# A change to a kernel

A Trainium2 kernel in Tile. Each change is traced through the code before it is run; then its result is given, and at the end why.

## The inputs

From the reference program:

~~~python
D_MODEL = 1024
BATCH = 1
SEQ = 256
DEPTH = 2
GRID_W = 64
CTX_LEN = 256
HEAD_DIM = 64
NA_HEADS = 8
NA_WIDTH = NA_HEADS * HEAD_DIM
NA_WIN_ROWS = 8
NA_WIN_COLS = 16
NA_QBLOCK_COLS = 16
NA_KBLOCK_COLS = 2 * NA_WIN_COLS
LRU_WIDTH = D_MODEL // 2
LRU_BLOCKS = 8
LRU_BLOCK = LRU_WIDTH // LRU_BLOCKS
LRU_CONV_W = 4
LRU_C = 8.0
MIX_WIDTH = NA_WIDTH + LRU_WIDTH
MIX_IN_WIDTH = 3 * NA_WIDTH + 2 * LRU_WIDTH
FNET_GROUPS = 4
N_EXPERTS = 16
N_EXPERT_GROUPS = 4
EXPERTS_PER_GROUP = N_EXPERTS // N_EXPERT_GROUPS
TOP_K = 2
D_FF_EXPERT = 512
N_EVEN_LAYERS = (DEPTH + 1) // 2
N_ODD_LAYERS = DEPTH // 2
RMS_EPS = 1e-6
MASK_VALUE = -1e30
kernel_name = "hybrid_na_rglru_fnet_grouped_moe"
~~~

The reference program's inputs, by name, type and shape:

~~~text
x: float32 [1, 256, 1024]
c: float32 [1, 1024]
ctx: float32 [1, 256, 1024]
c_ctx: float32 [1024]
ada_w: float32 [2, 1024, 6144]
ada_b: float32 [2, 6144]
norm_mix: float32 [2, 1024]
norm_ffn: float32 [2, 1024]
mix_w_in: float32 [1, 1024, 2560]
mix_w_out: float32 [1, 1024, 1024]
na_q_norm: float32 [1, 64]
na_k_norm: float32 [1, 64]
na_rpb: float32 [1, 8, 15, 31]
lru_conv_w: float32 [1, 4, 512]
lru_conv_b: float32 [1, 512]
lru_gate_r_w: float32 [1, 2, 8, 64, 64]
lru_gate_r_b: float32 [1, 2, 512]
lru_gate_i_w: float32 [1, 2, 8, 64, 64]
lru_gate_i_b: float32 [1, 2, 512]
lru_lambda: float32 [1, 2, 512]
fnet_w_out: float32 [1, 1024, 1024]
router_w: float32 [1024, 16]
router_bias: float32 [16]
moe_w_gate: float32 [2, 16, 1024, 512]
moe_w_up: float32 [2, 16, 1024, 512]
moe_w_down: float32 [2, 16, 512, 1024]
~~~

## The kernel

This version passes the check below. Parts that the changes do not touch are left out, as marked.

~~~python
from collections import deque
from contextlib import ExitStack, nullcontext
import concourse.bass as bass
import concourse.tile as tile
from concourse import mybir
from concourse._compat import with_exitstack
F32 = mybir.dt.float32
F32R = mybir.dt.float32r
BF16 = mybir.dt.bfloat16
I32 = mybir.dt.int32
AF = mybir.ActivationFunctionType
ALU = mybir.AluOpType
AX = mybir.AxisListType
D = 1024
T = 256
NH = 8
NE = 16
CAP = 64
EPS = 1e-6
NEG = 1e30
# ... lines 21 to 37 stand in the diff
W_V = ('01001010', '00001321', '22220000')
HALVES = (0, 512, 1024)
CUTS = (0, 256, 512, 768, 1024)
class Chunk:
    def __init__(self, stream, name, src, by_cols=False):
        self.stream = stream
        self.name = name
        self.by_cols = by_cols
        self.src = [src[i] for i in range(2)]
        self.n = src.shape[2]
# ... lines 48 to 51 left out
    def __getitem__(self, index):
        _, k, *cols = index
# ... lines 54 to 61 left out
    def used(self, k):
        if (k + 1) % self.n == 0:
            self.done(k // self.n)
    def keep(self, i):
        return self.stream.where.pop((self.name, i))[0]
class Stream:
    def __init__(self, nc, pool, n):
        self.nc = nc
        self.pool = pool
        self.free = deque(range(n))
        self.items = deque()
        self.where = {}
        self.chunks = {}
# ... lines 75 to 77 left out
    def add(self, items):
        for it in items:
            self.items.extend([(it, 0), (it, 1)] if isinstance(it, Chunk) else [it])
# ... lines 81 to 98 left out
    def get(self, name):
        return self.chunks[name]
# ... lines 101 to 127 left out
):
    nc = tc.nc
    ve, ac, te, gp = nc.vector, nc.scalar, nc.tensor, nc.gpsimd
    ENG = {"v": ve, "g": gp}
    const = ctx.enter_context(tc.tile_pool(name="const", bufs=1))
    slots = ctx.enter_context(tc.tile_pool(name="slots", bufs=1))
    data = ctx.enter_context(tc.tile_pool(name="data", bufs=1))
    tiny = ctx.enter_context(tc.tile_pool(name="tiny", bufs=1))
    ps = ctx.enter_context(tc.tile_pool(name="ps", bufs=4, space=bass.MemoryType.PSUM))
    def acc(name="acc"):
        return ps.tile([128, 512], F32, tag="acc", name=name)
    def wps(name="w"):
        return ps.tile([128, 512], F32, tag="w", name=name, bufs=3)
    def gps(name="g"):
        return ps.tile([128, 512], F32, tag="g", name=name, bufs=1)
    def buf(name, tag, size, bufs):
        return data.tile([128, size], F32, tag=tag, name=name, bufs=bufs)
    def t8k(name):
        return buf(name, "t8k", 2048, 2)
    def t4k(name):
        return buf(name, "t4k", 1024, 4)
    def t2k(name):
        return buf(name, "t2k", 520, 4)
    def t1k(name):
        return buf(name, "t1k", 256, 2)
    def a8(name, shape):
        return data.tile(shape, F32, tag="a8", name=name)
    def b8(name, shape):
        return data.tile(shape, F32, tag="b8", name=name)
    def tn(shape, name, dt=F32, bufs=1):
        return tiny.tile(shape, dt, tag=name, name=name, bufs=bufs)
    st = Stream(nc, slots, NSLOT)
    def ada_item(l, j):
        return st.chunk(("a", l, j), ada_w[l, j])
    def win_item(i):
        return st.chunk(("win", i), w_in[i])
    def exp_items(l):
        order = [(n, p) for p in range(NE // 2) for n in "gud"]
        if l == 1:
            order[-6:] = [(n, p) for ns in ("gu", "d") for p in (6, 7) for n in ns]
        r = []
        for n, p in order:
            pair = [st.chunk((n, l, e), {"g": moe_g, "u": moe_u, "d": moe_d}[n][l, e], n == "d")
                    for e in (2 * p, 2 * p + 1)]
            if (l, n, p) == (1, "d", 7):
# ... lines 173 to 180 stand in the diff
    smA = data.tile([94, 128], F32, tag="t1k", name="smA", bufs=2)
    smB = data.tile([96, 128], F32, tag="t1k", name="smB", bufs=2)
    cst = const.tile([128, 352], F32, name="cst")
    rw = const.tile([128, 8, 32], F32, name="rw")
    rb = const.tile([128, NE], F32, name="rb")
    nc.sync.dma_start(out=smA, in_=small[0:94, :])
    nc.sync.dma_start(out=smB, in_=small[94:190, :])
    nc.sync.dma_start(out=cst, in_=consts)
    ident = cst[:, 0:128]
    ones = cst[:, 128:256]
    iota1 = cst[:, 256:320]
    ties = cst[:, 320:336].rearrange("p (a b) -> p a b", a=4)
    pick = cst[:, 336:352]
    xt = data.tile([128, 2, D], F32, tag="x", name="xt")
    xc = b8("xc", [128, 2, D])
# ... lines 196 to 210 left out
    for tb in range(2):
        nc.sync.dma_start(out=xt[:, tb], in_=x_in[tb * 128:(tb + 1) * 128, :])
    for tb in range(2):
# ... lines 214 to 227 left out
    g_ffn = [cols[:, 32:40], cols[:, 40:48]]
# ... lines 229 to 235 left out
    ada_b = [cols[:, 94:142], cols[:, 142:190]]
    sc32 = const.tile([128, 8, 32], F32, name="sc32")
# ... lines 238 to 240 left out
    ve.tensor_scalar(qn8, qn, 0.125, None, op0=ALU.mult)
    eps = const.tile([128, 1], F32, name="eps")
    ve.memset(eps, EPS)
    junk = const.tile([128, 1], F32, name="junk")
    cnt = const.tile([128, 2, 128], BF16, name="cnt")
    before = t1k("before")[:, 0:128]
# ... lines 247 to 249 left out
    modc = [const.tile([128, 48], F32, name=f"modc{l}") for l in range(2)]
    modx = const.tile([128, 16], F32, name="modx")
    a_col = {}
    def table(f, dep):
        return ac.activation(junk, dep, f, scale=0.0, bias=eps)
    def ada_te(l, parts, with_ctx=False, ps_=gps, after=None, used=None, late=False):
        p = ps_("gv")
        m = 32 * len(parts)
        for k in range(8):
            for q, (W, c, _) in enumerate(parts):
                te.matmul(out=p[32 * q:32 * q + 32, 0:128], lhsT=sc32[:, k, :], rhs=W[:, k, c:c + 128],
                          start=(k == 0), stop=(k == 7))
            if used:
                used(k)
        r = t1k("gvr")
        with tc.issue_after(after.ins) if after else nullcontext():
            ac.activation(r[0:m, 0:128], p[0:m, 0:128], AF.Copy)
        def turn():
            te.transpose(p[:, 128:128 + m], r[0:m, 0:128], ident[0:m, 0:m])
            return finish
        def finish():
            q = 0
            while q < len(parts):
                o, n = parts[q][2], 1
                while q + n < len(parts) and parts[q + n][2] == o + n:
                    n += 1
                for first, dst in ((128, modc[l]), (129, modx))[:2 if with_ctx else 1]:
                    e = first + 32 * (q + n - 1) + 1
# ... lines 278 to 286 stand in the diff
            yield
        second = ada_te(l, [(W, q * 128, 4 * j + q) for q in range(4)], ps_=wps, used=W.used, late=True)
# ... lines 289 to 308 stand in the diff
        eng.tensor_tensor(dst_l, src, dst_h.bitcast(F32), op=ALU.subtract)
    def split_w(W, eng=gp):
        t = t4k("wp").bitcast(F32R)
        h, lo = t[:, 0:512], t[:, 512:1024]
        with tc.high_priority(PRI):
            split(h, W, lo, eng)
        return h, lo
    def mm3(p, lhs, rhs, start, stop):
        te.matmul(out=p, lhsT=lhs[0], rhs=rhs[0], start=start, stop=False)
        te.matmul(out=p, lhsT=lhs[0], rhs=rhs[1], start=False, stop=False)
        te.matmul(out=p, lhsT=lhs[1], rhs=rhs[0], start=False, stop=stop)
    def scale_col(name, mod, o, gain, s=slice(0, 8)):
        if name not in a_col:
            a_col[name] = const.tile([128, 8], F32, name=name)
        ve.scalar_tensor_tensor(a_col[name][:, s], mod[:, o + s.start:o + s.stop], 1.0, gain[:, s],
                                op0=ALU.add, op1=ALU.mult)
        return a_col[name]
    def gate_rows(l, o):
        dg = t4k("dg")
        dv = dg.rearrange("p (k c) -> p k c", k=8)
        gp.tensor_tensor(dv, ident[:, None, :].to_broadcast([128, 8, 128]),
                         modc[l][:, o:o + 8, None].to_broadcast([128, 8, 128]), op=ALU.mult)
        g = data.tile([128, D], F32, tag="gate", name="gate")
        for h in range(2):
            p = wps("gb")
            te.matmul(out=p, lhsT=ones, rhs=dg[:, h * 512:(h + 1) * 512], start=True, stop=True)
            ac.activation(g[:, h * 512:(h + 1) * 512], p, AF.Copy)
        return g
    def rms_scale(src, dst, tb):
        ss = tn([128, 1], "ss", bufs=2)
        jk = t2k("jk")[:, 0:512].bitcast(BF16)
        ac.activation(jk, src[:, tb], AF.Square, accum_out=ss)
        rs = tn([128, 1], "rs", bufs=2)
        ac.activation(rs, ss, AF.Sqrt, scale=1.0 / D, bias=eps)
        ve.reciprocal(rs, rs)
        return ve.tensor_scalar(dst[:, tb], src[:, tb], rs, None, op0=ALU.mult)
    class Task:
        def __init__(self, *gens):
            self.gens = deque(gens)
        def __call__(self, n=1):
            while n > 0 and self.gens:
                if next(self.gens[0], self) is self:
                    self.gens.popleft()
                else:
                    n -= 1
            return not self.gens
# ... lines 355 to 359 left out
        ac.activation(z, z, AF.Exp, scale=-1.0)
# ... lines 361 to 365 left out
        ve.tensor_scalar(den, z, 2.0, None, op0=ALU.add)
        ve.reciprocal(den, den)
        s1 = tn([128, 8], "sp3")
        ve.tensor_tensor(s1, z, den, op=ALU.mult)
        s2 = tn([128, 8], "sp4")
        ve.tensor_tensor(s2, s1, s1, op=ALU.mult)
# ... lines 372 to 376 left out
        ve.tensor_tensor(pl, pl, s1, op=ALU.mult)
        ve.scalar_tensor_tensor(pl, pl, 2.0, neg, op0=ALU.mult, op1=ALU.add)
        ve.tensor_scalar(spm8, pl, -8.0, None, op0=ALU.mult)
        ve.tensor_scalar(sp4, pl, 4.0, None, op0=ALU.mult)
# ... lines 381 to 383 left out
    xn = a8("xn", [128, 2, D])
    for tb in range(2):
        rms_scale(xt, xn, tb)
    for tb in range(2):
        rms_scale(xc, xc, tb)
    def transposed(k):
        p = wps("tp")
# ... lines 391 to 411 left out
    def channels(p, w, n, k):
        for b in range(4):
            c = slice(b * 128, (b + 1) * 128)
            first, last = (True, True) if n == 512 else (b % 2 == 0, b % 2 == 1)
            mm3(p[b], (w[0][:, c], w[1][:, c]), (hH[k][:, 0:n], hL[k][:, 0:n]), k == 0 and first, k == 7 and last)
    xp = [acc("xb") for _ in range(4)]
# ... lines 418 to 420 left out
    for u in range(len(units0) + 1):
        if u < len(units0):
            ks = units0[u]
            ada_first(ks)
            tp = {k: transposed(k) for k in ks}
# ... lines 426 to 430 left out
        if u:
            for k in units0[u - 1]:
                channels(xp, wx.pop(k), 512, k)
    s_bg = [a_s[0].keep(i) for i in range(2)]
    s_kq = [a_s[2].keep(i) for i in range(2)]
    bg = [st.tile(s, "bg") for s in s_bg]
    bias_t = [t[:, 0:1536].rearrange("p (h m c) -> p h m c", h=4, m=6) for t in bg]
    gw = [t[:, 1536:2048].rearrange("p (d b j) -> p d b j", d=2, b=4) for t in bg]
    for g in range(2):
        nc.sync.dma_start(out=gw[g], in_=gate_w[:, g])
    named = {"K": [win_item(WK)], "G": [win_item(WGB)], "V": [win_item(WV)],
             "B": [(bias_t[i], na_bias[:, 4 * i:4 * i + 4]) for i in range(2)],
             "o": [st.chunk(("wo", 1), w_out[1])], "p": [st.chunk(("wo", 0), w_out[0])]}
    ada = iter(ADA)
# ... lines 445 to 454 stand in the diff
            c.done(i)
    kT, qg = (st.tile(s, "kq") for s in s_kq)
    kr = [qg[:, 512 * t:512 * t + 512] for t in range(4)]
    kT = kT.rearrange("p (h t) -> p h t", h=4)
    qT = qg[:, 0:1024].rearrange("p (h t) -> p h t", h=4)
    gTf = qg[:, 1024:2048]
    gT = gTf.rearrange("p (b t) -> p b t", b=4)
    xcT = a8("xcT", [128, 4, 512])
    xvs = []
    for cb in range(4):
        xv = t2k("xb").rearrange("p (s t) -> p s t", s=2)
        gp.memset(xv[:, :, 0:2], 0.0)
        gp.memset(xv[:, :, 258:260], 0.0)
        ac.activation(xv[:, :, 2:258], xp[cb].rearrange("p (s t) -> p s t", s=2), AF.Copy)
        xvs.append(xv)
    def convolution():
        for cb in range(4):
# ... lines 472 to 493 left out
    def head_norm(ps_, dstT, gain):
        n = len(ps_)
        ss = tn([128, 4, 8], "hs", bufs=2)
# ... lines 497 to 514 left out
    yl = data.tile([128, D], F32, tag="gate", name="yl")
    yv = yl.rearrange("p (b t) -> p b t", b=4)
    class Recurrence:
        def __init__(self, d):
            self.d = d
        def gates(self):
# ... lines 521 to 525 left out
                    p = wps("gp")
# ... lines 527 to 532 left out
        def scan(self):
# ... lines 534 to 542 left out
            for cb in range(4):
# ... lines 544 to 546 left out
                ac.activation(R[:, cb], R[:, cb], AF.Sqrt)
                yield
            for cb in range(4):
                ve.scalar_tensor_tensor(A[:, cb], A[:, cb], 1.0, R[:, cb], op0=ALU.add, op1=ALU.mult)
                ve.tensor_scalar(R[:, cb], t2[cb][:, 0:512], -1.0, 1.0, op0=ALU.mult, op1=ALU.add)
                gp.tensor_tensor(I[:, cb], I[:, cb], A[:, cb], op=ALU.mult)
                yield
            for cb in range(4):
                h = A[:, cb]
                if d == 0:
                    ve.tensor_tensor_scan(h[:, 256:512], R[:, cb, 256:512], I[:, cb, 256:512], 0.0,
                                          op0=ALU.mult, op1=ALU.add)
                    ve.tensor_tensor_scan(yv[:, cb], R[:, cb, 0:256], I[:, cb, 0:256], h[:, 511:512],
                                          op0=ALU.mult, op1=ALU.add)
                else:
                    ve.tensor_tensor_scan(h[:, ::-1], R[:, cb, ::-1], I[:, cb, ::-1], 0.0, op0=ALU.mult, op1=ALU.add)
# ... lines 563 to 569 stand in the diff
    scan = [Task(r.scan()) for r in rec]
    side = Task(*[ada_step(*a) for a in ADA])
    qp = [acc("qp") for _ in range(2)]
    for n, _ in enumerate(gemm(st.get(("win", WQ)), lambda w, k: rows(qp, w, 2, k), EQ)):
        conv(1)
        side(int(W_Q[n]))
# ... lines 576 to 578 left out
    qr = [t2k("qr")[:, 0:512] for _ in range(2)]
    evacuate(qp, qr)
    side(1)
    kp = [acc("kp") for _ in range(4)]
    for n, _ in enumerate(gemm(st.get(("win", WK)), lambda w, k: rows(kp, w, 4, k), EK)):
        gates[0](int(W_K[1][n]))
        scan[0](int(W_K[2][n]))
# ... lines 586 to 592 left out
    for n, _ in enumerate(gemm(st.get(("win", WGB)), lambda w, k: channels(gbp, w, 256, k), EG)):
# ... lines 594 to 599 left out
    scan[0](99)
# ... lines 601 to 603 left out
    vp = [acc("vp") for _ in range(4)]
    for n, _ in enumerate(gemm(st.get(("win", WV)), lambda w, k: rows(vp, w, 4, k), EV)):
# ... lines 606 to 608 left out
        gates[1](int(W_V[2][n]))
        scan[1](int(W_V[1][n]))
        if n == 6:
            ac.activation(gTf, gTf, AF.Gelu_apprx_tanh)
        if n % 4 == 3:
# ... lines 614 to 620 stand in the diff
    catH = t8k("catH").bitcast(F32R).rearrange("p (b t) -> p b t", b=8)
    catL = t8k("catL").bitcast(F32R).rearrange("p (b t) -> p b t", b=8)
    def cat_rec():
        for b in range(4):
            gp.tensor_tensor(yv[:, b], gT[:, b], yv[:, b], op=ALU.mult)
            split(catH[:, 4 + b], yv[:, b], catL[:, 4 + b], gp)
            yield
    units = [(h + i, tb) for h in range(0, NH, 2) for tb in range(2) for i in range(2)]
    s_of, P_of, PT_of = {}, {}, {}
    def scores(us):
        for u in us:
            s_of[u] = wps("s")
# ... lines 633 to 638 left out
    def softmax(u):
        h, tb = units[u]
# ... lines 641 to 644 left out
        ve.tensor_reduce(mx, s, axis=AX.X, op=ALU.max, negate=True)
        P = t2k("P")[:, 0:512]
        sm = tn([128, 1], "sm", bufs=4)
        ac.activation(P, s, AF.Exp, bias=mx, accum_out=sm)
# ... lines 649 to 652 left out
        ve.tensor_scalar(P, P, sm, None, op0=ALU.mult)
    def probs_t(u):
        h, tb = units[u]
        if tb == 0:
            PT_of[h] = t4k("PT").rearrange("p (c t) -> p c t", c=4)
        P, _ = P_of.pop(u)
# ... lines 659 to 669 left out
    def attention():
        n = len(units)
        for u in range(n + 4):
            if u < n and u % 2 == 0:
                scores((u, u + 1))
            if u == n - 1:
                for s in s_kq:
                    st.give(s)
            if 0 <= u - 1 < n:
                softmax(u - 1)
                if u % 8 == 0:
                    st.give(s_bg[u // 8 - 1])
# ... lines 682 to 685 left out
            if u >= 4 and (u - 4) % 4 == 3:
                weighted(units[u - 4][0] - 1)
            yield
    def add_gated(p, gate, tb, c, eng=ve):
        n = c.stop - c.start
# ... lines 691 to 699 stand in the diff
            if h:
# ... lines 701 to 786 stand in the diff
            d = buf("cmp", "gva", 512, 1)[:, 0:128].rearrange("p (n a b) -> p n a b", a=4, b=4)[:, 0:n]
            ve.tensor_tensor(d, val[:, :, None, :].to_broadcast([128, n, 4, 4]),
                             val[:, :, :, None].to_broadcast([128, n, 4, 4]), op=ALU.subtract)
            ve.tensor_tensor(d, d, ties[:, None].to_broadcast([128, n, 4, 4]), op=ALU.is_gt)
            r = tn([128, n, 4], name)
            ve.reduce_sum(r.rearrange("p n c -> p (n c)"), d.rearrange("p n c i -> p (n c) i"), axis=AX.X)
# ... lines 793 to 795 left out
        top = tn([128, 8, 4], "top")
        ve.scalar_tensor_tensor(top, pe, 2.0, sv, op0=ALU.is_lt, op1=ALU.mult)
        gs = tn([128, 2, 4], "gs")
        ve.reduce_sum(gs.rearrange("p t g -> p (t g)"), top, axis=AX.X)
        pg = place(gs, 2, "pg")
        ing = tn([128, 8], "ing")
        ve.tensor_scalar(ing, pg.rearrange("p t g -> p (t g)"), 0.0, None, op0=ALU.is_equal)
        oh = tn([128, 2, NE], "oh", BF16)
        ve.scalar_tensor_tensor(oh.rearrange("p t (g e) -> p (t g) e", e=4), pe, 2.0,
                                ing[:, :, None].to_broadcast([128, 8, 4]), op0=ALU.is_lt, op1=ALU.mult)
        rk = wps("rk")
        te.matmul(out=rk[:, 0:32], lhsT=cnt[:, 0], rhs=oh.rearrange("p t e -> p (t e)"), start=True, stop=False)
# ... lines 808 to 837 stand in the diff
                    yield xg
# ... lines 839 to 869 stand in the diff
                for h in range(2):
                    for n, y in enumerate((yH, yL)):
                        te.matmul(out=yacc[tb * 2 + h], lhsT=ST[:, tb * 128:(tb + 1) * 128], rhs=y[:, h * 512:(h + 1) * 512],
                                  start=(p == 0 and n == 0), stop=(n == 1 and p == (6 if store else 7)))
        def finish(c, yH, yL, ST):
            n = c.stop - c.start
            w = wps("z")
            z = [w[:, tb * n:tb * n + n] for tb in range(2)]
            for tb in range(2):
                for i, y in enumerate((yH, yL)):
                    te.matmul(out=z[tb], lhsT=ST[:, tb * 128:(tb + 1) * 128], rhs=y[:, c], start=(i == 0), stop=(i == 1))
            for tb in range(2):
                add_gated(z[tb], gate, tb, c)
                (nc.sync, nc.scalar)[tb].dma_start(out=out[tb * 128:(tb + 1) * 128, c], in_=xt[:, tb, c])
        def up(p, xg):
            i0 = 2 * (p % 2)
            gu = [wps("g"), wps("u")]
            for n, q in zip("gu", gu):
                W = [st.get((n, l, 2 * p + i)) for i in range(2)]
# ... lines 889 to 897 left out
            w = gps("st")
# ... lines 899 to 906 left out
            w = gps("at")
# ... lines 908 to 912 left out
        def down(p, aT, gcol, ST, between=()):
            last = store and p == 7
            yH = t4k("yH").bitcast(F32R)
            yL = t4k("yL").bitcast(F32R)
            W = [st.get(("d", l, 2 * p + i)) for i in range(2)]
# ... lines 918 to 920 left out
            for n, c in enumerate(cs):
# ... lines 922 to 930 left out
                elif last:
                    finish(cs[n - 1], yH, yL, ST)
                if c.stop % 512 == 0:
                    for i in range(2):
                        W[i].done(c.start // 512)
            if last:
                finish(cs[-1], yH, yL, ST)
            return p, yH, yL, ST
        with tc.manual_schedule(engines={mybir.EngineType.PE}):
            for p in range(6 if store else 8):
                if p == 2:
                    scatter(*pend)
                    pend = None
# ... lines 944 to 954 stand in the diff
                    nxt = gather(p // 2 + 1)
                if p < 6 and not pend:
                    xg_ = next(nxt)
                act_t = transposed_act(u[1])
                if pend:
                    scatter(*pend, (1,))
                    if p < 6:
                        xg_ = next(nxt)
# ... lines 963 to 971 stand in the diff
                u6 = up(6, xg)
                scatter(*pend)
                t6 = transposed_act(u6[1])
                u7 = up(7, xg)
                t7 = []
                pend = down(6, t6, *u6[2:], between=[lambda: t7.append(transposed_act(u7[1]))])
                def others():
                    scatter(*pend)
                    for i in (0, 2, 1, 3):
                        add_gated(yacc[i], gate, i // 2, slice(i % 2 * 512, i % 2 * 512 + 512), gp)
# ... lines 982 to 984 left out
        return yacc, gate
    def overflow(l, ci, over, xh, xl, a2, b2, gate):
        n = nc.values_load(ci[0:1, 0:1], min_val=0, max_val=T)
        with tc.If(n > CAP):
            h2T = t8k("oh").rearrange("p (k t) -> p k t", k=8)
# ... lines 990 to 1001 left out
            for e in range(NE):
                for f in range(4):
                    fs = slice(f * 128, (f + 1) * 128)
                    p = wps("og")
                    for j, src in enumerate((moe_g, moe_u)):
                        W = t4k("ow").rearrange("p (k f) -> p k f", k=8)
                        for i in range(2):
                            nc.gpsimd.dma_start(out=W[:, 4 * i:4 * i + 4], in_=src[l, e, i, :, :, fs])
                        for k in range(8):
                            te.matmul(out=p[:, j * 256:(j + 1) * 256], lhsT=W[:, k], rhs=h2T[:, k], start=(k == 0), stop=(k == 7))
                    a = t1k("oa")
                    ac.activation(a, p[:, 0:256], AF.Silu)
                    ve.tensor_tensor(a, a, p[:, 256:512], op=ALU.mult)
                    for h in range(2):
                        c = slice(h * 512, (h + 1) * 512)
                        Wd = t2k("owd")[:, 0:512]
                        nc.gpsimd.dma_start(out=Wd, in_=moe_d[l, e, h, :, f])
                        for tb in range(2):
                            y = wps("oy")
                            te.matmul(out=y, lhsT=a[:, tb * 128:(tb + 1) * 128], rhs=Wd, start=True, stop=True)
# ... lines 1022 to 1055 stand in the diff
        for b in range(2):
            k = dict(start=(b == 0), stop=(b == 1))
            te.matmul(out=q3, lhsT=dt[:, b, 129:257], rhs=Yg[:, :, b, 129:256], **k)
            te.matmul(out=c3, lhsT=dt[:, b, 0:128], rhs=Yg[:, :, b, 0:129], **k)
            te.matmul(out=n3[0:32], lhsT=dt[:, b, 128:160], rhs=Yg[:, :, b, 0:129], **k)
        qs = t2k("qs")[:, 0:254].rearrange("p (g t) -> p g t", g=2)
        ac.activation(qs, q3, AF.Copy)
        fm = [t2k("fm")[:, 0:512].rearrange("p (g t) -> p g t", g=2) for _ in range(2)]
        for i, (first, second) in enumerate(((ALU.subtract, ALU.add), (ALU.add, ALU.subtract))):
            f = fm[i]
            ac.activation(f[:, :, 0:129:128], c3[:, :, 0:129:128], AF.Copy)
            ve.tensor_tensor(f[:, :, 1:128], c3[:, :, 1:128], qs, op=first)
            ve.tensor_tensor(f[:, :, 255:128:-1], c3[:, :, 1:128], qs, op=second)
# ... lines 1069 to 1081 stand in the diff
    import numpy as np
    f = np.float32
    r = {}
    r["x_in"] = np.asarray(x)[0]
    r["ctx_in"] = np.asarray(ctx)[0]
    r["ada_w"] = np.asarray(ada_w).reshape(2, 2, 4, 128, 12, 512).transpose(0, 4, 1, 3, 2, 5)
    r["w_in"] = np.asarray(mix_w_in)[0].reshape(2, 4, 128, 5, 512).transpose(3, 0, 2, 1, 4)
    r["w_out"] = np.asarray(mix_w_out)[0].reshape(2, 2, 2, 128, D).transpose(0, 1, 3, 2, 4)
    order = np.concatenate([np.arange(129), np.arange(255, 128, -1)])
    r["fnet_w"] = np.asarray(fnet_w_out)[0].reshape(4, 256, D)[:, order]
    r["fnet_w"] = r["fnet_w"].reshape(2, 2, 2, 128, D).transpose(0, 1, 3, 2, 4)
    r["moe_g"] = np.asarray(moe_w_gate).reshape(2, NE, 2, 4, 128, 512).transpose(0, 1, 2, 4, 3, 5)
    r["moe_u"] = np.asarray(moe_w_up).reshape(2, NE, 2, 4, 128, 512).transpose(0, 1, 2, 4, 3, 5)
    r["moe_d"] = np.asarray(moe_w_down).reshape(2, NE, 4, 128, 2, 512).transpose(0, 1, 4, 3, 2, 5)
    cc = np.stack([np.asarray(c)[0].reshape(8, 128), np.asarray(c_ctx).reshape(8, 128)], axis=1).reshape(16, 128)
# ... lines 1097 to 1122 left out
    cst = np.zeros((128, 352), f)
# ... lines 1124 to 1149 left out
~~~

## The check

Each version is built for the chip and then run in the instruction-level simulator with its race detector on. The run must end, and the outputs must be finite and agree with the reference within bounds. A version can fail by a data race, a semaphore race, a deadlock, NaN or inf, wrong values, a read of memory that it has not written, or a refusal by the build. The simulator fills memory that was never written with NaN and refuses most reads of bytes that still belong to an earlier tile. Tile gives a tile its slot at its first write; tiles of one tag take their slots in the order in which the code first writes them, while other ready work may be reordered; a deadlock over slots is found when the kernel is built. The race detector takes semaphore waits and drains, with what follows from them, as order. Queue order serves between TensorE's matmuls and transposes, except in the row-tile case below; on another engine it does not order a compute instruction's write after an earlier compute instruction's read, whatever the distance. It also counts as data races, when nothing orders them, two engines on one PSUM bank and 32-partition quadrant, reads included; two matmuls from different row tiles of one tiling mode into one bank and quadrant; and two Pool instructions in which different Q7 cores both read or both write the same 16 partitions, the cores being counted from each operand's start partition. A wait on an engine's compute instruction covers its earlier compute instructions. Most reads of SBUF or PSUM bytes last written under another tensor's name are refused, padding included.

## Change 1, to the kernel above

~~~diff
--- before.py
+++ after.py
@@ -21,17 +21,17 @@
 NSLOT = 16
 PRI = 50
 LOW = 60
-ADA = [(0, 4), (0, 5), (0, 6), (0, 7), (0, 8), (0, 9), (1, 0), (1, 2), (1, 1), (1, 3), (1, 6)]
-FILL0 = [[(0, 10), (0, 11)], [(1, 4), (1, 5)], []]
-FILL1 = [[(1, 10), (1, 11)], [], []]
-BESIDE = [(1, j) for j in (7, 8, 9)]
-ORDER = 'aaKaaBaGaaVaaapoa'
+ADA = [(0, 4), (0, 5), (0, 6), (0, 7), (0, 8), (0, 9), (1, 0), (1, 2), (1, 1), (1, 3), (1, 6), (1, 7), (1, 4)]
+FILL0 = [(0, 10), (0, 11), (1, 5)]
+FILL1 = [(1, 10), (1, 11)]
+BESIDE = [(1, 8), (1, 9)]
+ORDER = 'aaKaaBaGaaVaaaapoaa'
 EK = 'gvggvggv'
 EQ = 'gggggggg'
 EG = 'vgvgvgvg'
 EV = 'ggvggvgg'
 EO = 'ggvggvggvggvggvg'
-EF = 'vvggggvggvvggvgg'
+EF = 'gggvggvggvggvggv'
 W_Q = '11101010'
 W_K = ('00100010', '22220000', '00001222')
 W_G = ('00010000', '22221000')
@@ -173,8 +173,6 @@
                 r += [(c, a // 512, slice(a % 512, a % 512 + b - a)) for a, b in zip(CUTS, CUTS[1:]) for c in pair]
             else:
                 r += [(c, i) for i in range(2) for c in pair]
-            if l == 0 and n == "d" and p - 4 in range(len(BESIDE)):
-                r.append(ada_item(*BESIDE[p - 4]))
         return r
     WQ, WK, WV, WXB, WGB = range(5)
     s_h = [st.take() for _ in range(4)]
@@ -278,9 +276,6 @@
                     ve.tensor_tensor(dst[:, o:o + n], p[:, first + 32 * q:e:32], ada_b[l][:, o:o + n], op=ALU.add)
                 q += n
         return turn if late else turn()
-    def ada_pe(l, j, ps_=gps, after=None):
-        W = st.get(("a", l, j))
-        return ada_te(l, [(W, q * 128, 4 * j + q) for q in range(4)], ps_=ps_, after=after, used=W.used)
     def ada_step(l, j):
         W = st.get(("a", l, j))
         while not W.ready(1):
@@ -289,20 +284,39 @@
         yield
         second()()
         yield
-    def ada_inplace(l, j):
+    def ada_lanes(l, j):
         W = st.get(("a", l, j))
         r = W[:, 0]
         ve.tensor_scalar(r, r, sc32[:, 0, 0:1], None, op0=ALU.mult)
         for k in range(1, 8):
             ve.scalar_tensor_tensor(r, W[:, k], sc32[:, k, 0:1], r, op0=ALU.mult, op1=ALU.add)
+            yield
         W.done(1)
-        yield
+    def ada_sum(l, j):
+        W = st.get(("a", l, j))
         p = wps("gv")
         for q in range(4):
-            te.matmul(out=p[:, q:q + 1], lhsT=r[:, q * 128:(q + 1) * 128], rhs=ones[:, 0:1], start=True, stop=True)
+            te.matmul(out=p[:, q:q + 1], lhsT=W[:, 0, q * 128:(q + 1) * 128], rhs=ones[:, 0:1], start=True, stop=True)
         c4 = slice(4 * j, 4 * j + 4)
         ve.tensor_tensor(modc[l][:, c4], p[:, 0:4], ada_b[l][:, c4], op=ALU.add)
         W.done(0)
+    def ada_parts(l, j, p, stops=()):
+        W = st.get(("a", l, j))
+        for k in range(8):
+            for q in range(4):
+                te.matmul(out=p[32 * q:32 * q + 32, 0:128], lhsT=sc32[:, k, :], rhs=W[:, k, q * 128:(q + 1) * 128],
+                          start=(k == 0), stop=(k == 7))
+            W.used(k)
+            if k in stops:
+                yield
+        yield
+        r = t1k("gvr")
+        ac.activation(r[:, 0:128], p[:, 0:128], AF.Copy)
+        yield
+        te.transpose(p[:, 128:256], r[:, 0:128], ident)
+        yield
+        c4 = slice(4 * j, 4 * j + 4)
+        ve.tensor_tensor(modc[l][:, c4], p[:, 128:256:32], ada_b[l][:, c4], op=ALU.add)
         yield
     def split(dst_h, src, dst_l, eng):
         ac.activation(dst_h, src, AF.Copy)
@@ -445,10 +459,10 @@
     for c in ORDER:
         st.add(named[c] if c in named else [ada_item(*next(ada))])
     st.add([(rw, router_w), (rb, router_b[None, :].to_broadcast([128, NE]))])
-    st.add([ada_item(*a) for n in FILL0 for a in n])
+    st.add([ada_item(*a) for a in (FILL0[2], *FILL0[:2])])
     st.add(exp_items(0))
     st.add([st.chunk(("fw", h), fnet_w[h]) for h in range(2)])
-    st.add([ada_item(*a) for n in FILL1 for a in n])
+    st.add([ada_item(*a) for a in BESIDE + FILL1])
     st.add(exp_items(1))
     for c in (a_s[1], a_s[3], Wx):
         for i in range(2):
@@ -563,7 +577,8 @@
                     ve.tensor_tensor(yv[:, cb], yv[:, cb], h[:, 0:256], op=ALU.add)
                 yield
     by_hand = ExitStack()
-    by_hand.enter_context(tc.manual_schedule(engines={mybir.EngineType.PE}))
+    by_hand.enter_context(tc.manual_schedule(engines={te.engine}))
+    engines = {te.engine, ve.engine, ac.engine, gp.engine}
     conv = Task(convolution())
     rec = [Recurrence(d) for d in range(2)]
     gates = [Task(r.gates()) for r in rec]
@@ -614,7 +629,8 @@
             st.give(s_h[n // 4])
             st.give(s_h[2 + n // 4])
     hq(99)
-    scan[1](99)
+    by_hand.close()
+    by_hand.enter_context(tc.manual_schedule(engines=engines))
     v = a8("v", [128, 4, 512])
     for t in range(4):
         ac.activation(v[:, t], vp[t], AF.Copy)
@@ -691,9 +707,7 @@
         m = t2k("gm")
         ve.tensor_tensor(m[:, 0:n], p, gate[:, c], op=ALU.mult)
         eng.tensor_tensor(xt[:, tb, c], xt[:, tb, c], m[:, 0:n], op=ALU.add)
-    def project(srcH, srcL, W, order, on):
-        p = [acc("mix") for _ in range(4)]
-        steps = [(k, h) for k in order for h in range(2)]
+    def project(srcH, srcL, W, steps, on, last):
         def piece(i):
             k, h = steps[i]
             r = split_w(W(k // 4)[:, k % 4, h * 512:(h + 1) * 512], ENG[on[i]])
@@ -701,86 +715,131 @@
                 W(k // 4).used(k % 4)
             return r
         w = {i: piece(i) for i in range(2)}
-        for i, (k, h) in enumerate(steps):
+        yield
+        p = {}
+        for _, h in steps:
+            for tb in range(2):
+                if (h, tb) not in p:
+                    p[h, tb] = acc("mix")
+        for i in range(16):
             if i + 2 < 16:
                 w[i + 2] = piece(i + 2)
-            if i < 14:
+            for n in () if i in range(16 - last, 15) else range(16 - last, 16) if i == 15 else (i,):
+                k, h = steps[n]
                 for tb in range(2):
                     c = slice(tb * 128, (tb + 1) * 128)
-                    mm3(p[tb * 2 + h], (srcH[:, k, c], srcL[:, k, c]), w[i], i < 2, False)
-            elif i == 15:
-                for tb in range(2):
-                    c = slice(tb * 128, (tb + 1) * 128)
-                    for h in range(2):
-                        mm3(p[tb * 2 + h], (srcH[:, k, c], srcL[:, k, c]), w[14 + h], False, True)
+                    mm3(p[h, tb], (srcH[:, k, c], srcL[:, k, c]), w[n], k == steps[0][0], k == steps[-1][0])
             yield p
     att = Task(attention())
     cat = Task(cat_rec())
-    mix = project(catH, catL, lambda h: st.get(("wo", h)), (4, 5, 6, 7, 0, 1, 2, 3), EO)
+    mix = project(catH, catL, lambda h: st.get(("wo", h)), [(k, h) for k in (4, 5, 6, 7, 0, 1, 2, 3) for h in range(2)], EO, 2)
     for u in range(20):
         att()
-        if u < 6:
+        if u < 10:
             side(1)
-        if 2 <= u < 6:
+        scan[1](3 if u < 3 else 0)
+        if 3 <= u < 7:
             cat()
         if u >= 6:
-            mp = next(mix)
+            next(mix)
     side(99)
     att(99)
-    gate = gate_rows(0, 16)
-    for mp in mix:
-        pass
-    by_hand.close()
-    def normed(p4, gate, into=None):
-        xn = t8k("xn").rearrange("p (t c) -> p t c", t=2) if into is None else into
-        table(AF.Sqrt, p4[0][:, 0:1])
+    def warm(n, rhs=cst):
+        p = gps("warm")
+        for _ in range(n):
+            te.matmul(out=p[:, 0:352], lhsT=ones, rhs=rhs, start=True, stop=True)
+    ss = tn([128, 2, 2], "ssq")
+    def add_part(p, gate, h, tb):
+        c = slice(h * 512, (h + 1) * 512)
+        add_gated(p[h, tb], gate, tb, c)
+        jk = t2k("jk")[:, 0:256].bitcast(BF16)
+        ac.activation(jk, xt[:, tb, c], AF.Square, accum_out=ss[:, h, tb:tb + 1])
+    def rms(r, e0, tb):
+        ac.activation(r[:, tb:tb + 1], ss[:, 1, tb:tb + 1], AF.Sqrt, scale=1.0 / D, bias=e0[:, tb:tb + 1])
+    def first_half():
+        e0 = tn([128, 2], "e0", bufs=2)
+        ve.tensor_scalar(e0, ss[:, 0], 1.0 / D, EPS, op0=ALU.mult, op1=ALU.add)
+        return e0
+    def router_weights(l):
+        a2 = scale_col(f"a2_{l}", modc[l], 32, g_ffn[l])
+        w2 = rw[:, :, 16:32]
+        ve.tensor_tensor(w2, rw[:, :, 0:16], a2[:, :, None].to_broadcast([128, 8, 16]), op=ALU.mult)
+        bw = t2k("bw")[:, 0:128]
+        ve.tensor_tensor(bw.rearrange("p (k e) -> p k e", k=8), rw[:, :, 0:16],
+                         modc[l][:, 24:32, None].to_broadcast([128, 8, 16]), op=ALU.mult)
+        cp = gps("cp")
+        te.matmul(out=cp[:, 0:128], lhsT=ones, rhs=bw, start=True, stop=True)
+        crow = tn([128, NE], "crow")
+        ve.reduce_sum(crow, cp[:, 0:128].rearrange("p (k e) -> p e k", k=8), axis=AX.X)
+        return a2, crow
+    class Logits:
+        def __init__(self):
+            self.xT = t8k("xT").rearrange("p (k t) -> p k t", k=8)
+            self.p = {}
+        def turn(self, h, tb):
+            for kk in (2 * h, 2 * h + 1):
+                if tb == 0:
+                    self.p[kk] = wps("tp")
+                for i in range(2):
+                    k = 2 * kk + i
+                    te.transpose(self.p[kk][:, (2 * i + tb) * 128:(2 * i + tb + 1) * 128], xt[:, tb, k * 128:(k + 1) * 128], ident)
+        def copy(self, kk, eng):
+            pv = self.p[kk].rearrange("p (k t) -> p k t", k=2)
+            if eng is ac:
+                ac.activation(self.xT[:, 2 * kk:2 * kk + 2], pv, AF.Copy)
+            else:
+                eng.tensor_copy(self.xT[:, 2 * kk:2 * kk + 2], pv)
+        def products(self, h):
+            if h == 0:
+                self.lv = acc("lg")[:, 0:32].rearrange("p (t e) -> p t e", t=2)
+            for k in range(4 * h, 4 * h + 4):
+                for tb in range(2):
+                    te.matmul(out=self.lv[:, tb], lhsT=self.xT[:, k, tb * 128:(tb + 1) * 128], rhs=rw[:, k, 16:32],
+                              start=(k == 0 and tb == 0), stop=(k == 7 and tb == 1))
+    def moe(l, p4, gate, lg, a2, crow, store):
+        b2 = modc[l][:, 24:32]
+        fills = (FILL0, FILL1)[l]
+        third = ada_parts(*fills[2], gps("gv"), (2, 5)) if len(fills) > 2 else iter(())
+        r = tn([128, 2], "rr", bufs=2)
+        add_part(p4, gate, 1, 0)
+        e0 = first_half()
+        rms(r, e0, 0)
+        if l == 0:
+            lg.turn(0, 0)
+            lg.turn(0, 1)
+            lg.copy(0, ac)
+            lg.copy(1, ac)
+        next(third, 0)
+        lg.products(0)
+        lg.turn(1, 0)
+        next(third, 0)
+        add_part(p4, gate, 1, 1)
+        rms(r, e0, 1)
+        lg.turn(1, 1)
+        lg.copy(2, ve)
+        lg.copy(3, ac)
+        ve.reciprocal(r, r)
+        table(AF.Sigmoid, eps)
+        next(third, 0)
+        lg.products(1)
+        pieces = [ada_parts(*a, wps("gv")) for a in fills[:2]]
+        for f in pieces:
+            next(f)
+        sc = tn([128, 2, NE], "sc")
         for tb in range(2):
-            for h in range(2):
-                add_gated(p4[tb * 2 + h], gate, tb, slice(h * 512, (h + 1) * 512))
-            last = rms_scale(xt, xn, tb)
-        return xn, last
-    def moe(l, xn, store):
-        a2 = scale_col(f"a2_{l}", modc[l], 32, g_ffn[l])
-        b2 = modc[l][:, 24:32]
-        pre = table(AF.Sigmoid, xn[:, 1, 0:1])
-        fins = fill(l, 0, pre)
-        h2T = t8k("h2T").rearrange("p (k t) -> p k t", k=8)
-        for kk in range(4):
-            p = wps("tp")
-            for i in range(4):
-                k = 2 * kk + i // 2
-                at = te.transpose(p[:, i * 128:(i + 1) * 128], xn[:, i % 2, k * 128:(k + 1) * 128], ident)
-            for i in range(2):
-                k = 2 * kk + i
-                pv = p[:, i * 256:(i + 1) * 256]
-                if i:
-                    ve.tensor_scalar(h2T[:, k], pv, a2[:, k:k + 1], b2[:, k:k + 1], op0=ALU.mult, op1=ALU.add)
-                else:
-                    ac.activation(h2T[:, k], pv, AF.Identity, scale=a2[:, k:k + 1], bias=b2[:, k:k + 1])
-        for f in fins:
-            f()
-        lg = wps("lg")
-        last = ac.activation(junk, h2T[:, 6, 0:1], AF.Sigmoid, scale=0.0, bias=eps)
-        for k in range(8):
-            q = slice(32 * (k % 4), 32 * (k % 4) + 32)
-            at = te.matmul(out=lg[q, 0:T], lhsT=rw[:, k, :], rhs=h2T[:, k, :], start=(k < 4), stop=(k >= 4))
-        lr = t1k("lr")
-        ve.tensor_copy(lr, lg[:, 0:T])
-        lv = lg[:, T:T + 32].rearrange("p (t e) -> p t e", t=2)
-        for tb in range(2):
-            at = te.matmul(out=lv[:, tb], lhsT=lr[:, tb * 128:(tb + 1) * 128], rhs=pick, start=True, stop=True)
-        sc = tn([128, 2, NE], "sc")
-        ac.activation(sc, lv, AF.Sigmoid)
-        pre = table(AF.Silu, sc[:, 0, 0:1])
-        with tc.issue_after(at.ins):
-            fins = fill(l, 1, pre)
+            ve.scalar_tensor_tensor(sc[:, tb], lg.lv[:, tb], r[:, tb:tb + 1], crow, op0=ALU.mult, op1=ALU.add)
+        ac.activation(sc, sc, AF.Sigmoid)
         xh = b8("xh", [128, 2, D]).bitcast(F32R)
         xl = a8("xl", [128, 2, D]).bitcast(F32R)
-        with tc.issue_after(last.ins):
-            for tb in range(2):
-                ac.activation(xh[:, tb], xn[:, tb], AF.Copy)
         for tb in range(2):
-            gp.tensor_tensor(xl[:, tb], xn[:, tb], xh[:, tb].bitcast(F32), op=ALU.subtract)
+            ac.activation(xh[:, tb], xt[:, tb], AF.Copy, scale=r[:, tb:tb + 1])
+            for f in (third, pieces[0]) if tb == 0 else (pieces[1],):
+                next(f, 0)
+        table(AF.Silu, eps)
+        def low(h, tb):
+            c = slice(h * 512, (h + 1) * 512)
+            ve.scalar_tensor_tensor(xl[:, tb, c], xt[:, tb, c], r[:, tb:tb + 1], xh[:, tb, c].bitcast(F32),
+                                    op0=ALU.mult, op1=ALU.subtract)
         sel = tn([128, 2, NE], "sel")
         ve.tensor_tensor(sel, sc, rb[:, None, :].to_broadcast([128, 2, NE]), op=ALU.add)
         def place(val, n, name):
@@ -808,30 +867,67 @@
         te.matmul(out=rk[:, 16:32], lhsT=cnt[:, 1], rhs=oh[:, 0], start=False, stop=True)
         te.matmul(out=rk[:, 32:48], lhsT=cnt[:, 1], rhs=oh[:, 0], start=True, stop=False)
         te.matmul(out=rk[:, 32:48], lhsT=cnt[:, 1], rhs=oh[:, 1], start=False, stop=True)
+        for f in (third, *pieces):
+            next(f, 0)
+        warm(2)
+        low(0, 0)
+        rank = tn([128, 2, NE], "rank")
+        ve.scalar_tensor_tensor(rank, rk[:, 0:32].rearrange("p (t e) -> p t e", t=2), 1.0, oh, op0=ALU.add, op1=ALU.mult)
+        def rows_of(e, n):
+            S = t2k("S")[:, 0:512].bitcast(F32R)
+            s4 = S.rearrange("p (t e c) -> p t e c", t=2, e=n)
+            ve.tensor_tensor(s4, iota1[:, None, None, :].to_broadcast([128, 2, n, 64]),
+                             rank[:, :, e:e + n, None].to_broadcast([128, 2, n, 64]), op=ALU.is_equal)
+            return S
+        def modulate_rows(xg, p, kk):
+            for i in range(2):
+                k = 2 * kk + i
+                pv = p[:, i * 256:(i + 1) * 256]
+                if i:
+                    ve.tensor_scalar(xg[:, k], pv, a2[:, k:k + 1], b2[:, k:k + 1], op0=ALU.mult, op1=ALU.add)
+                else:
+                    ac.activation(xg[:, k], pv, AF.Identity, scale=a2[:, k:k + 1], bias=b2[:, k:k + 1])
+        sg_of = {}
+        def gated_rows(b, S):
+            SG = buf("SG", "gva", 512, 1)
+            gp.tensor_tensor(SG.rearrange("p (t e c) -> p t e c", t=2, e=4),
+                             S.rearrange("p (t e c) -> p t e c", t=2, e=4).bitcast(F32),
+                             gates[:, :, 4 * b:4 * b + 4, None].to_broadcast([128, 2, 4, 64]), op=ALU.mult)
+            sg_of[b] = SG
+        S = rows_of(0, 4)
+        xg = t8k("xg").rearrange("p (k c) -> p k c", k=8)
+        xp = [acc("xg") for _ in range(4)]
+        for n, xx in enumerate((xh, xl)):
+            for kk in range(4):
+                if n and kk % 2 == 0:
+                    for tb in range(2):
+                        if kk + tb:
+                            low(kk // 2, tb)
+                for i in range(2):
+                    k = 2 * kk + i
+                    for tb in range(2):
+                        te.matmul(out=xp[kk][:, i * 256:(i + 1) * 256], lhsT=xx[:, tb, k * 128:(k + 1) * 128],
+                                  rhs=S[:, tb * 256:(tb + 1) * 256], start=(n + i + tb == 0), stop=(n + i + tb == 3))
+                if n:
+                    modulate_rows(xg, xp[kk], kk)
+        for f in (third, *pieces):
+            next(f, 0)
         gates = tn([128, 2, NE], "gates")
         ve.tensor_tensor(gates, sc, oh, op=ALU.mult)
         sg = tn([128, 2], "sg")
         ve.reduce_sum(sg, gates, axis=AX.X)
         ve.reciprocal(sg, sg)
         ve.tensor_tensor(gates, gates, sg[:, :, None].to_broadcast([128, 2, NE]), op=ALU.mult)
-        rank = tn([128, 2, NE], "rank")
-        ve.scalar_tensor_tensor(rank, rk[:, 0:32].rearrange("p (t e) -> p t e", t=2), 1.0, oh, op0=ALU.add, op1=ALU.mult)
         cm = tn([128, 1], "cm")
         ve.reduce_max(cm, rk[:, 32:48], axis=AX.X)
         ci = tn([128, 1], "ci", I32)
         ve.tensor_copy(ci, cm)
         over = tn([128, 2, NE], "over")
-        at = ve.scalar_tensor_tensor(over, rank, float(CAP), gates, op0=ALU.is_gt, op1=ALU.mult)
-        with tc.issue_after(at.ins):
-            for f in fins:
-                f()
-        sg_of = {}
+        ve.scalar_tensor_tensor(over, rank, float(CAP), gates, op0=ALU.is_gt, op1=ALU.mult)
+        gated_rows(0, S)
+        by_hand.close()
         def gather(b):
-            e = 4 * b
-            S = t2k("S")[:, 0:512].bitcast(F32R)
-            s4 = S.rearrange("p (t e c) -> p t e c", t=2, e=4)
-            ve.tensor_tensor(s4, iota1[:, None, None, :].to_broadcast([128, 2, 4, 64]),
-                             rank[:, :, e:e + 4, None].to_broadcast([128, 2, 4, 64]), op=ALU.is_equal)
+            S = rows_of(4 * b, 4)
             xg = t8k("xg").rearrange("p (k c) -> p k c", k=8)
             for kk in range(4):
                 if kk == 2:
@@ -839,31 +935,16 @@
                 p = wps("xg")
                 for i in range(2):
                     k = 2 * kk + i
-                    n = 0
-                    for xx in (xh, xl):
+                    for n, xx in enumerate((xh, xl)):
                         for tb in range(2):
-                            at_xg[0] = te.matmul(out=p[:, i * 256:(i + 1) * 256], lhsT=xx[:, tb, k * 128:(k + 1) * 128],
-                                                 rhs=S[:, tb * 256:(tb + 1) * 256], start=(n == 0), stop=(n == 3))
-                            n += 1
-                for i in range(2):
-                    k = 2 * kk + i
-                    pv = p[:, i * 256:(i + 1) * 256]
-                    if i:
-                        ve.tensor_scalar(xg[:, k], pv, a2[:, k:k + 1], b2[:, k:k + 1], op0=ALU.mult, op1=ALU.add)
-                    else:
-                        ac.activation(xg[:, k], pv, AF.Identity, scale=a2[:, k:k + 1], bias=b2[:, k:k + 1])
-            SG = buf("SG", "gva", 512, 1)
-            gp.tensor_tensor(SG.rearrange("p (t e c) -> p t e c", t=2, e=4), s4.bitcast(F32),
-                             gates[:, :, e:e + 4, None].to_broadcast([128, 2, 4, 64]), op=ALU.mult)
-            sg_of[b] = SG
+                            te.matmul(out=p[:, i * 256:(i + 1) * 256], lhsT=xx[:, tb, k * 128:(k + 1) * 128],
+                                      rhs=S[:, tb * 256:(tb + 1) * 256], start=(n + tb == 0), stop=(n + tb == 2))
+                modulate_rows(xg, p, kk)
+            gated_rows(b, S)
             yield xg
         def half(i):
             return slice(64 * i, 64 * i + 64)
         yacc = [acc("ya") for _ in range(4)]
-        at_xg = [None]
-        xg = [*gather(0)][-1]
-        with tc.issue_after(at_xg[0].ins):
-            fins = fill(l, 2)
         pend = None
         def scatter(p, yH, yL, ST, tbs=(0, 1)):
             for tb in tbs:
@@ -944,11 +1025,6 @@
                     gate = gate_rows(l, 40)
                     overflow(l, ci, over, xh, xl, a2, b2, gate)
                 u = up(p, xg)
-                if l == 0 and p - 5 in range(len(BESIDE)):
-                    next(beside)
-                if p == 0:
-                    for f in fins:
-                        f()
                 if pend:
                     scatter(*pend, (0,))
                 if p < 6 and p % 2 == 0:
@@ -963,9 +1039,6 @@
                 if p == 5 and l == 0:
                     load_dft()
                 pend = down(u[0], act_t, *u[2:])
-                if l == 0 and p - 4 in range(len(BESIDE)):
-                    beside = ada_inplace(*BESIDE[p - 4])
-                    next(beside)
                 if p % 2 == 1 and p < 7:
                     xg = xg_
             if store:
@@ -1022,34 +1095,57 @@
                             m = t2k("om")[:, 0:512]
                             ve.scalar_tensor_tensor(m, y, over[:, tb, e:e + 1], gate[:, c], op0=ALU.mult, op1=ALU.mult)
                             ve.tensor_tensor(xt[:, tb, c], xt[:, tb, c], m, op=ALU.add)
-    def fill(l, n, after=None):
-        return [ada_pe(*a, ps_=(gps, wps)[i], after=after) for i, a in enumerate((FILL0, FILL1)[l][n])]
     def load_dft():
         dts.append(t2k("dft")[:, 0:514].rearrange("p (t c) -> p t c", t=2))
         st.items.appendleft((dts[0], dft))
         st.pump()
     dts = []
-    xn, _ = normed(mp, gate)
-    yacc, gate = moe(0, xn, False)
-    xn, last = normed(yacc, gate, a8("xn", [128, 2, D]))
-    dt = dts[0]
+    a2, crow = router_weights(0)
+    gate = gate_rows(0, 16)
+    for mp in mix:
+        pass
+    table(AF.Sqrt, eps)
+    for tb in range(2):
+        add_part(mp, gate, 0, tb)
+    yacc, gate = moe(0, mp, gate, Logits(), a2, crow, False)
+    by_hand.enter_context(tc.manual_schedule(engines=engines))
     a1 = scale_col("a1_1", modc[1], 8, g_mix[1])
     b16 = const.tile([128, 8], F32, name="b16")
     ve.tensor_scalar(b16, modc[1][:, 0:8], 16.0, None, op0=ALU.mult)
+    table(AF.Sqrt, eps)
+    dt = dts[0]
+    dr = t2k("dr")[:, 0:514].rearrange("p (t c) -> p t c", t=2)
+    r = tn([128, 2], "rr", bufs=2)
+    yp = {(h, tb): yacc[tb * 2 + h] for tb in range(2) for h in range(2)}
+    for tb in range(2):
+        add_part(yp, gate, 0, tb)
+    add_part(yp, gate, 1, 0)
+    warm(6, xt[:, 1, 0:352])
+    e0 = first_half()
+    rms(r, e0, 0)
+    add_part(yp, gate, 1, 1)
+    warm(4, xt[:, 0, 512:864])
+    rms(r, e0, 1)
+    for tb in range(2):
+        ve.reciprocal(r[:, tb:tb + 1], r[:, tb:tb + 1])
+        ve.tensor_scalar(dr[:, tb], dt[:, tb], r[:, tb:tb + 1], None, op0=ALU.mult)
+    beside = Task(*[ada_lanes(*a) for a in BESIDE])
+    mix = project(fH := b8("fH", [128, 8, T]).bitcast(F32R), fL := a8("fL", [128, 8, T]).bitcast(F32R),
+                  lambda h: st.get(("fw", h)), [(k, h) for b in (0, 4) for h in range(2) for k in range(b, b + 4)], EF, 1)
     Y = t8k("Y").rearrange("p (k c) -> p k c", k=8)
     for cb in range(8):
         p = wps("f1")
         for tb in range(2):
-            te.matmul(out=p[:, 0:257], lhsT=xn[:, tb, cb * 128:(cb + 1) * 128], rhs=dt[:, tb], start=(tb == 0), stop=(tb == 1))
+            te.matmul(out=p[:, 0:257], lhsT=xt[:, tb, cb * 128:(cb + 1) * 128], rhs=dr[:, tb], start=(tb == 0), stop=(tb == 1))
         y = Y[:, cb]
         ve.tensor_scalar(y[:, 0:129], p[:, 0:129], a1[:, cb:cb + 1], None, op0=ALU.mult)
+        ac.activation(y[:, 129:256], p[:, 130:257], AF.Copy, scale=a1[:, cb:cb + 1])
         ve.tensor_tensor(y[:, 0:1], y[:, 0:1], b16[:, cb:cb + 1], op=ALU.add)
-        ac.activation(y[:, 129:256], p[:, 130:257], AF.Copy, scale=a1[:, cb:cb + 1])
-    fH = b8("fH", [128, 8, T]).bitcast(F32R)
-    fL = a8("fL", [128, 8, T]).bitcast(F32R)
-    for gp2 in range(2):
-        Yg = Y[:, 4 * gp2:4 * gp2 + 4].rearrange("p (g b) c -> p g b c", g=2)
-        pc, pn, pq = acc("pc"), acc("pn"), acc("pq")
+        if cb > 4:
+            beside(1)
+    def group(n):
+        Yg = Y[:, 4 * n:4 * n + 4].rearrange("p (g b) c -> p g b c", g=2)
+        pc, pn, pq = acc("pc"), gps("pn"), acc("pq")
         c3 = pc[:, 0:258].rearrange("p (g t) -> p g t", g=2)
         n3 = pn[:, 0:258].rearrange("p (g t) -> p g t", g=2)
         q3 = pq[:, 0:254].rearrange("p (g t) -> p g t", g=2)
@@ -1069,13 +1165,30 @@
             if i:
                 ac.activation(f[0:1, :, 0:129], n3[0:1], AF.Copy)
                 ac.activation(f[0:1, :, 255:128:-1], n3[0:1, :, 1:128], AF.Copy)
-            fh, fl = (z.rearrange("p (g m) t -> p g m t", m=2)[:, 2 * gp2:2 * gp2 + 2, i] for z in (fH, fL))
+        for i, f in enumerate(fm):
+            fh, fl = (z.rearrange("p (g m) t -> p g m t", m=2)[:, 2 * n:2 * n + 2, i] for z in (fH, fL))
             split(fh, f, fl, ve)
+    group(0)
+    group(1)
+    next(mix)
     gate = gate_rows(1, 16)
-    for mp in project(fH, fL, lambda h: st.get(("fw", h)), range(8), EF):
-        pass
-    xn, _ = normed(mp, gate)
-    moe(1, xn, True)
+    lg = Logits()
+    for n, mp in enumerate(mix):
+        beside(1)
+        if n in (10, 11):
+            ada_sum(*BESIDE[n - 10])
+        if n == 11:
+            table(AF.Sqrt, eps)
+            for tb in range(2):
+                add_part(mp, gate, 0, tb)
+        if n == 12:
+            a2, crow = router_weights(1)
+        if n == 13:
+            lg.turn(0, 0)
+            lg.turn(0, 1)
+            lg.copy(0, ac)
+            lg.copy(1, ac)
+    moe(1, mp, gate, lg, a2, crow, True)
 def lay_out(x, c, ctx, c_ctx, ada_w, ada_b, norm_mix, norm_ffn, mix_w_in, mix_w_out, na_q_norm, na_k_norm, na_rpb,
             lru_conv_w, lru_conv_b, lru_gate_r_w, lru_gate_r_b, lru_gate_i_w, lru_gate_i_b, lru_lambda,
             fnet_w_out, router_w, router_bias, moe_w_gate, moe_w_up, moe_w_down):
~~~

### Trace

1. Hunks in order.
 - Constants: ADA grows to 13 items, the FILL lists become flat, BESIDE loses (1,7), and ORDER and EF change.
 - `exp_items` no longer carries BESIDE items; the stream adds them before `FILL1`.
 - `ada_pe` and `ada_inplace` go. `ada_lanes`, `ada_sum` and `ada_parts` come; `ada_parts` uses a caller's PSUM tile, tag `t1k` and `modc`.
 - `manual_schedule` now names `te`, `ve`, `ac` and `gp` from after the V gemm on.
 - `project` takes steps and `last`, yields once first, and takes tag `acc`.
 - New helpers: `warm` (tag `g`), `add_part`, `rms`, `router_weights` (tag `g`), `Logits` (tags `t8k`, `w`, `acc`).
 - `moe` is rewritten: `third` on tag `g`, `pieces` on tag `w`, then `rk`, `warm(2)`, and the first gather on `acc`. `by_hand.close()` follows it.
 - Odd layer: scaled `dr`, `warm` on tag `g`, `pn` moved to `gps`, `ada_lanes` beside it.

2. Constants. 'aaKaaBaGaaVaaaapoaa' holds 2+2+1+2+4+2 = 13 a's, and ADA has 13 entries, so `next(ada)` does not run dry. EF has 16 letters for 16 steps. The fill stream order is (1,5), (0,10), (0,11). In `moe`, `third` is (1,5) and starts first, and `pieces` are (0,10) and (0,11), so consumption follows the stream.

3. `project` in layer 0. Its first `next` yields None. `for u in range(20)` calls `next(mix)` for u = 6..19, 14 calls: one empty and i = 0..12. `for mp in mix` then does i = 13, 14, 15. With `last=2`, i = 14 issues nothing and i = 15 issues n = 14 and 15. For n = 13, k = 2, which is not `steps[-1][0]` = 3, so stop is False; n = 14 and 15 carry stop for h = 0 and 1. Each accumulation has one start and one stop. Closed.

4. `project` in layer 1. Its steps are (k,h) with b in (0,4), and `last=1`. Step 0 is (0,0), step 4 is (0,1), step 8 is (4,0), step 11 is (7,0), step 15 is (7,1). At n = 11 stop is True for h = 0 and `add_part(mp, gate, 0, tb)` reads it, so the enumerate index must equal i. The empty yield was taken by `next(mix)` beforehand, so it does.

5. `modc` readers. `router_weights(0)` reads columns 24..39, which are j = 6..9, all in ADA and finished by `side(99)`. `gate_rows(0, 16)` reads j = 4, 5. `a1` needs (1,2) and (1,3), and `b16` needs (1,0) and (1,1), all in ADA. `gate_rows(1, 16)` needs (1,4), from ADA, and (1,5), written only by `third`, so layer 0's `third` is really used. `router_weights(1)` reads j = 6..9: 6 and 7 come from ADA, 8 and 9 from `ada_sum` at n = 10, 11, before n = 12.

6. Does tag `w` (3 banks) run out in `moe(0)`? `tp[0]` and `tp[1]` take two and are copied by `ac`. `tp[2]` takes the third and `tp[3]` a freed one. The two `pieces` follow as copies 1, 2 and 3 drain, and `rk` takes the last. No other `wps` write comes before both `pieces` end. Not exhausted.

7. Does tag `t1k` (2 slots) block on three `gvr` tiles? `third` and `pieces[0]` write theirs at tb = 0; `pieces[1]` writes at tb = 1 and needs a slot that `third`'s transpose frees. That transpose follows the `rk` matmuls on PE. Those need `oh` from `ve`, and its printed inputs come from `sc`, written by `ac` before the blocked copy. The chain therefore advances, and `ac` resumes after the transpose.

8. Tag `g` (`bufs=1`) in `moe(0)`. `third = ada_parts(*fills[2], gps("gv"), (2, 5))`, and `len(fills)` is 3, so it is real. Its six trips:
 - trip 1, after `lg.copy(1, ac)`: k = 0..2, the first write, so `gv` takes the only slot;
 - trip 2, after `lg.turn(1, 0)`: k = 3..5;
 - trip 3, after `table(AF.Sigmoid, eps)`: k = 6, 7, then the yield after the loop;
 - trip 4, in the tb = 0 pass: `ac.activation(r[:, 0:128], p[:, 0:128], AF.Copy)`;
 - trip 5, after the `rk` matmuls: `te.transpose(p[:, 128:256], r[:, 0:128], ident)`;
 - trip 6, after the whole xg loop: `ve.tensor_tensor(modc[l][:, c4], p[:, 128:256:32], ...)`.
 Between trips 5 and 6 stands `warm(2)`, whose `p = gps("warm")` is first written by `te.matmul(out=p[:, 0:352], ...)`. With one slot, that write needs `gv` released, and `gv`'s last accessor is trip 6's `ve` read.

9. Can trip 6 run before `warm`? Both engines are in the manual schedule: `engines = {te.engine, ve.engine, ac.engine, gp.engine}` is entered before the attention, and `by_hand.close()` stands after `gated_rows(0, S)`. On `ve`, trip 6 follows `modulate_rows(xg, xp[kk], kk)` for kk = 0..3, whose i = 1 branch is `ve.tensor_scalar(xg[:, k], pv, ...)`. Those read `xp[kk]` after its n = 1 matmuls. On PE these matmuls follow `warm`.
 The cycle: the warm matmul waits for `gv`'s release; the release waits for trip 6 on `ve`; trip 6 stands behind `modulate_rows` on `ve`; `modulate_rows` waits for the xg matmuls; these stand behind `warm` on PE. With written order kept on both engines, no slot frees it.

10. Could another bank serve? `ps` gives `acc` 4, `w` 3 and `g` 1, eight banks in all, and `gps` names only tag `g`. Could `ve` pass trip 6 forward? Only if `manual_schedule` left `ve` free to reorder. The body of that context is not shown, but its name, and the hand-placed `next` calls around it, point to kept order.

11. Layer 1: `FILL1` has two items, so `third` is `iter(())`, and `warm(2)` meets a free slot. The odd layer's `warm(6, ...)` and `warm(4, ...)` release in PE order, and `group`'s `pn` is read by `ac` before `group(1)` needs it. Those uses of `g` close.

12. Other new operands. `rms` reads `e0` as an SBUF [128,1] bias. `copy` reads PSUM on `ac` or `ve`, never on Pool. `low` has SBUF operands only. `add_gated` with the default `ve` has one PSUM input. `ss` is written by `accum_out` before `first_half`. The left-out attention and scan lines cannot be judged for order on the four engines.

13. Weighing: the single-slot cycle of steps 8 and 9 does not depend on data or timing and sits in layer 0's MoE, so the build should meet it while placing slots. No race or refusal was found before it. The forecast is a deadlock over tag `g`, with the remaining doubt in how strictly `manual_schedule` keeps `ve` in order.

Verdict before the run: it deadlocks (chance of passing: 6 in 100).

### Result

The version deadlocked.

~~~text
DeadlockException: Deadlock detected!
Tile slot9_2744 (needed by I-2745, InstDMACopy from kernel.py::95) is waiting for a slot of tag 'slot9' (without tag= or offset=, a tile's tag is its name) of pool 'slots' (bufs=1); all of that tag's slots are held by slot9_2040.
Tile slot1_2746 (needed by I-2747, InstDMACopy from kernel.py::95) is waiting for a slot of tag 'slot1' (without tag= or offset=, a tile's tag is its name) of pool 'slots' (bufs=1); all of that tag's slots are held by slot1_2047.
Tile slot3_2756 (needed by I-2757, InstDMACopy from kernel.py::95) is waiting for a slot of tag 'slot3' (without tag= or offset=, a tile's tag is its name) of pool 'slots' (bufs=1); all of that tag's slots are held by slot3_2168.
Tile slot10_2758 (needed by I-2759, InstDMACopy from kernel.py::95) is waiting for a slot of tag 'slot10' (without tag= or offset=, a tile's tag is its name) of pool 'slots' (bufs=1); all of that tag's slots are held by slot10_2228.
Tile slot11_2768 (needed by I-2769, InstDMACopy from kernel.py::95) is waiting for a slot of tag 'slot11' (without tag= or offset=, a tile's tag is its name) of pool 'slots' (bufs=1); all of that tag's slots are held by slot11_2230.
Tile slot7_2770 (needed by I-2771, InstDMACopy from kernel.py::95) is waiting for a slot of tag 'slot7' (without tag= or offset=, a tile's tag is its name) of pool 'slots' (bufs=1); all of that tag's slots are held by slot7_2273.
Tile slot5_2780 (needed by I-2781, InstDMACopy from kernel.py::95) is waiting for a slot of tag 'slot5' (without tag= or offset=, a tile's tag is its name) of pool 'slots' (bufs=1); all of that tag's slots are held by slot5_2287.
Tile slot4_2782 (needed by I-2783, InstDMACopy from kernel.py::95) is waiting for a slot of tag 'slot4' (without tag= or offset=, a tile's tag is its name) of pool 'slots' (bufs=1); all of that tag's slots are held by slot4_2364.
Tile warm_2654 (needed by I-2655, InstMatmult from kernel.py::
[cut]
~~~

## Trying a fix

Steps 8 and 9 found this fault: `warm_2654`, needed by `I-2655`, an `InstMatmult`, is the first `warm(2)` product in `moe(0)`. The `slot` lines are DMAs queued up behind it. The message is cut at that line. A repair must put the last read of `gv` before `warm(2)`.

~~~diff
--- before.py
+++ after.py
@@ -870,4 +870,5 @@
         for f in (third, *pieces):
             next(f, 0)
+        next(third, 0)
         warm(2)
         low(0, 0)
~~~

The added trip lets `ve` read `gv` before `warm` is written; it needs only the transpose already issued on PE. The `next(f, 0)` after the gather then finds `third` finished and returns 0, and layer 1 has an empty iterator. The `pieces` stay on tag `w`, which nothing else takes until the manual part ends. The new order of `ve` adds no wait on later work. The odd layer, never reached so far, may hide a second fault. Chance of passing: 73 in 100.

The patched version passed the check.

The run confirms that the sixth trip ahead of `warm(2)` removes the deadlock and that no second fault follows; the patched version was not run on a chip. The patch cures the fault for the check. With it, `warm` and `low(0, 0)` stand behind the `gv` read. The cut message prints neither the tag nor the holder for `warm_2654`; that the holder is `gv` follows from the code and from the pass. "A repair must put the last read of `gv` before `warm(2)`" is too strict: leaving out `warm(2)` would end this cycle too. "finds `third` finished" is false: `third` is suspended at its last `yield`, and that call exhausts it. No like place shows.

## Why change 1 failed

The rule that decides is the check's own: a tile takes its slot at its first write, and `gps` sets `bufs=1`, so the slot is free only after the last access to the tile that holds it. With `ve` and PE both in written order, that access may not stand behind work that waits for the new tile. Before the change, every printed `manual_schedule`, the one inside `moe` included, named PE alone, and `moe` had no `warm` tile.

On a chip. The build stops while the instructions are being ordered, so no program exists and nothing reaches a chip.

The trace in hindsight. The forecast was right. Steps 8 and 9 decided it, and their count of six trips holds.

Steps 9 and 10 rested on a guess about `manual_schedule`, whose body is not printed. The deadlock, and the pass once the sixth trip moves ahead of `warm(2)`, bear that guess out: `ve` did not bring the read forward. Step 7 rested partly on left-out router lines. The patched version keeps the `gvr` tiles, the layer 1 uses of tag `g` and the tag `w` order that steps 6, 7 and 11 closed, and no second fault was named.

To carry over. When a hand-ordered section draws a new tile from a tag whose slots may all be held, count the trips of any generator that holds one. Check that the last access to the tile whose slot is needed does not stand behind work that waits, directly or through another engine, on the new tile's first write.
